# A change to a kernel

A Trainium2 kernel in raw Bass. Each change is traced through the code before it is run; then its result is given, and at the end why.

## The inputs

From the reference program:

~~~python
D_MODEL = 1024
BATCH = 1
SEQ = 256
DEPTH = 2
DEC_BATCH = 8
DEC_SEQ = 1
PAST_LEN = 2048
PAGE_SIZE = 128
GLA_HEADS = 4
GLA_DK = D_MODEL // 2 // GLA_HEADS
GLA_DV = D_MODEL // GLA_HEADS
GLA_RANK = 16
GLA_NORMALIZER = 16.0
GLA_CHUNK = 64
ATT_HEADS = 16
ATT_KV_HEADS = 4
ATT_DH = D_MODEL // ATT_HEADS
IDX_HEADS = 8
IDX_DH = 64
TOPK_MAX = 256
ATT_QBLK = 32
N_BUCKETS = 32
MAX_DISTANCE = 128
N_EXPERTS = 64
TOP_K = 8
N_GROUPS = 8
TOPK_GROUPS = 4
EXPERT_FF = 256
SHARED_FF = 256
ROUTE_SCALE = 2.5
MOE_BLK = 128
EPS = 1e-6
N_GLA_LAYERS = (DEPTH + 1) // 2
N_DSA_LAYERS = DEPTH // 2
kernel_name = 'gla_dsa_moe_hybrid_step'
~~~

The reference program's inputs, by name, type and shape:

~~~text
x_prompt: float32 [1, 256, 1024]
x_sample: float32 [8, 1, 1024]
c_prompt: float32 [1, 1024]
c_sample: float32 [8, 1024]
state_gla: float32 [1, 8, 4, 128, 256]
cache_k: float32 [1, 160, 128, 4, 64]
cache_v: float32 [1, 160, 128, 4, 64]
cache_idx_k: float32 [1, 160, 128, 64]
page_table: int32 [8, 16]
rel_bias: float32 [32, 16]
w_ada: float32 [2, 1024, 6144]
b_ada: float32 [2, 6144]
norm_mix: float32 [2, 1024]
norm_ffn: float32 [2, 1024]
norm_final: float32 [1024]
gla_w_in: float32 [1, 1024, 3088]
gla_w_g2: float32 [1, 16, 512]
gla_b_g2: float32 [1, 512]
gla_gnorm: float32 [1, 256]
gla_w_out: float32 [1, 1024, 1024]
dsa_w_in: float32 [1, 1024, 2120]
dsa_idx_ln_g: float32 [1, 64]
dsa_idx_ln_b: float32 [1, 64]
dsa_w_out: float32 [1, 1024, 1024]
moe_w_router: float32 [2, 1024, 64]
moe_router_bias: float32 [2, 64]
moe_w_gate: float32 [2, 64, 1024, 256]
moe_w_up: float32 [2, 64, 1024, 256]
moe_w_down: float32 [2, 64, 256, 1024]
shared_w_gate: float32 [2, 1024, 256]
shared_w_up: float32 [2, 1024, 256]
shared_w_down: float32 [2, 256, 1024]
~~~

## The kernel

This version passes the check below. Parts that the changes do not touch are left out, as marked.

~~~python
from contextlib import ExitStack
import math
import numpy as np
import concourse.bass as bass
from concourse import mybir
from concourse.bass import IndirectOffsetOnAxis, ds
F32 = mybir.dt.float32
BF16 = mybir.dt.bfloat16
I32 = mybir.dt.int32
U32 = mybir.dt.uint32
ALU = mybir.AluOpType
ACT = mybir.ActivationFunctionType
AX = mybir.AxisListType.X
P = 128
D = 1024
KT = D // P
SEQ, DEC = 256, 8
TOK = SEQ + DEC
TP = 3 * P
TT = 3
GH, GDK, GDV, CH = 4, 128, 256, 64
NE, TOPK, NG, TOPG, FF = 64, 8, 8, 4, 256
CAP = 64
NOV = 34
# ... lines 25 to 112 left out
    row = np.zeros(NDSAI, np.int32)
    for i, shift in enumerate(DIGITS[:-1]):
        row[7 * i:7 * i + 7] = np.arange(1, 8) << shift
    row[70] = 1
    return np.broadcast_to(row, (P, NDSAI)).copy()
VROW = {"mix": 0, "ffn": 16, "final": 32, "gnorm": 40, "bg2": 42, "lng": 46, "lnb": 47}
def build(nc, ins, outs):
    ctx = ExitStack()
    with ctx:
# ... lines 122 to 124 left out
        def S(name):
            if name not in sems:
                sems[name] = ctx.enter_context(nc.semaphore(name))
            return sems[name]
# ... lines 129 to 143 left out
        PS = ctx.enter_context(nc.psum_tensor("PS", [P, 8, 512], F32))
        cst = sb("cst", [P, NCONST])
        K = {k: cst[:, o:o + w] for k, (o, w) in CONST.items()}
        ring = sb("ring", [P, WS, 3, THIRD])
        xT = sb("xT", [P, KT, TOK])
        hT = sb("hT", [P, KT, TP])
        modT2 = sb("modT", [P, 2, 48, 9])
        modA = sb("modA", [P, KT, 9])
        cT = sb("cT", [P, KT, 32])
        vT = sb("vT", [P, 48])
        bT = sb("bT", [P, 96])
        rstd = sb("rstd", [P, TOK])
        mrow = sb("mrow", [P, 3 * 256])
        shT = sb("shT", [P, KT, TOK])
# ... lines 158 to 162 left out
        AW = 17088
        arena = sb("arena", [P, AW])
# ... lines 165 to 182 left out
        pe, dve, act, pool, sp = nc.tensor, nc.vector, nc.scalar, nc.gpsimd, nc.sync
        dv = Chain(dve, "dve_chain")
        ac = Chain(act, "act_chain")
        def bank(i, n=512):
            return PS[:, i, 0:n]
        def bc(ap, axis, n):
            ap = ap.unsqueeze(axis)
            shape = list(ap.shape)
            shape[axis] = n
            return ap.broadcast_to(shape)
# ... lines 193 to 210 left out
        def load_item(item, thirds):
# ... lines 212 to 214 left out
            for t, src in enumerate(thirds):
                dst = ring[:, s, t, :]
                if len(src.shape) == 3:
                    dst = dst.rearrange("p (k n) -> p k n", n=src.shape[2])
                sp.dma_start(dst, src).then_inc(S(f"slot_loaded{s}"), 16)
# ... lines 220 to 249 left out
        after = [(it_sh[0][0] + i) % WS for i in range(1, WS)]
# ... lines 251 to 282 left out
        def act_setup_loads():
# ... lines 284 to 286 left out
            act.dma_start(vrow[32:40, :], ins["norm_final"].rearrange("(k p) -> k p", p=P)).then_inc(S("setup_in"), 16)
# ... lines 288 to 320 left out
        def dve_setup():
# ... lines 322 to 324 left out
            dve.tensor_copy(ptx[0:DEC, :].rearrange("p (n r) -> p n r", r=8), bc(ptr[0:DEC, :], 2, 8)).then_inc(S("page_rep"), 1)
# ... lines 326 to 332 left out
            dv(dve.tensor_scalar(prow[:], PS[:, 1, 160:168], 8.0, K["row"], ALU.mult, ALU.add))
# ... lines 334 to 387 left out
        def act_ada_sum(u, b):
# ... lines 389 to 399 left out
            act.copy(mrow[:, c0:c0 + width // 4], PS[:, b, 0:width // 4]).then_inc(S("mod_rows"), 1)
        def dve_ada_unit(u, b):
# ... lines 402 to 404 left out
            dve.tensor_tensor(modT2[:, l, f0:f0 + 4 * n, :].rearrange("p (g j) c -> p j g c", j=n),
                              PS[:, b, 0:P * n].rearrange("p (j g c) -> p j g c", j=n, g=4)[:, :, :, 0:9],
                              bc(bT[:, 48 * l + f0:48 * l + f0 + 4 * n].rearrange("p (g j) -> p j g", j=n), 3, 9), ALU.add).then_inc(S("mod_T"), 1)
# ... lines 408 to 426 left out
        def act_late_rows(i, b, b2=None):
# ... lines 428 to 430 left out
            act.copy(late_rows(i)[:, 2, :], PS[:, b2 or b + 1, 0:256]).then_inc(S("mod_rows"), 1)
# ... lines 432 to 441 left out
        def dve_late(i, b, c0):
            dve.wait_ge(S("mod_fold"), i + 2)
            dve.tensor_tensor(modT2[:, 1, 6 * i:6 * i + 6, :], PS[:, b, c0:c0 + 96].rearrange("p (k c) -> p k c", c=16)[:, :, 0:9],
                              bc(bT[:, 48 + 6 * i:54 + 6 * i], 2, 9), ALU.add).then_inc(S("mod_T"), 1)
        norm_sq = arena[:, 0:KT * TOK].rearrange("p (k t) -> p k t", k=KT)
        XSQ = [0, 1, 9, 25, 33]
        COLS = [slice(0, P), slice(P, TOK)]
        def act_norm(n, sqbuf, b, between=None):
            if n % 2:
                for k in range(KT):
                    act.wait_ge(S("mix_added"), 8 * ((n - 1) // 2) + k + 1)
                    act.activation(sqbuf[:, k, :], xT[:, k, :], ACT.Square).then_inc(S("x_sq"), 1)
            elif n:
                for h in range(2):
                    for k in range(KT):
                        act.wait_ge(S("ffn_added"), 16 * (n // 2 - 1) + 8 * h + k + 1)
                        act.activation(sqbuf[:, k, COLS[h]], xT[:, k, COLS[h]], ACT.Square).then_inc(S("x_sq"), 1)
                for h in range(2):
                    act.wait_ge(S("x_ms"), n + (n // 2 - 1) + h + 1)
                    act.activation(rstd[:, COLS[h]], PS[:, b + h, COLS[h]], ACT.Sqrt, bias=K["eps"]).then_inc(S("x_rms"), 1)
                return
            else:
                act.wait_ge(S("x_new"), n + 1)
                act.activation(sqbuf[:], xT[:], ACT.Square).then_inc(S("x_sq"), 1)
            if between is not None:
                between()
            act.wait_ge(S("x_ms"), n + n // 2 + 1)
            act.activation(rstd[:], PS[:, b, 0:TOK], ACT.Sqrt, bias=K["eps"]).then_inc(S("x_rms"), 1)
        def pe_norm(n, sqbuf, b):
            if n:
                for h in range(2):
                    for k in range(KT):
                        pe.wait_ge(S("x_sq"), XSQ[n] + 8 * h + max(k, 3 * (1 - h)) + 1)
                        m = pe.matmul(PS[:, b + h, COLS[h]], K["ones1024"], sqbuf[:, k, COLS[h]], start=(k == 0), stop=(k == KT - 1))
                    m.then_inc(S("x_ms"), 1)
                return
            for k in range(KT):
                pe.wait_ge(S("x_sq"), XSQ[n] + (k + 1 if n else 1))
                m = pe.matmul(PS[:, b, 0:TOK], K["ones1024"], sqbuf[:, k, :], start=(k == 0), stop=(k == KT - 1))
            m.then_inc(S("x_ms"), 1)
        def pe_warm(n):
            for _ in range(n):
                pe.matmul(PS[:, 7, 0:256], K["ones1024"], cst[:, 0:256], start=True, stop=True)
# ... lines 485 to 489 left out
        def dve_rms(n):
            if n % 2 == 0 and n:
                for h in range(2):
                    dve.wait_ge(S("x_rms"), n + (n // 2 - 1) + h + 1)
# ... lines 494 to 496 left out
            dve.wait_ge(S("x_rms"), n + n // 2 + 1)
# ... lines 498 to 501 left out
        def dve_mod_scale(l, part):
            modT = modT2[:, l]
            scale = modT[:, 24 * part + 8:24 * part + 16, :]
# ... lines 505 to 529 left out
        def act_shift(n, l, part):
            shift = modT2[:, l, 24 * part:24 * part + 8, :]
            for k in range(KT):
                act.wait_ge(S("h_scaled"), KT * (n - 1) + k + 1)
                act.activation(hT[:, k, 0:SEQ], hT[:, k, 0:SEQ], ACT.Identity, bias=shift[:, k, 0:1]).then_inc(S("h_ready"), 1)
# ... lines 535 to 557 left out
        on = [ring[:, it_gout[0][0], 2, D * T:D * T + D] for T in range(2)] + [hT.rearrange("p k t -> p (k t)")[:, 2 * D:2 * D + GDV]]
# ... lines 559 to 736 left out
        def pe_out_proj(items, src, n):
            for k in range(KT):
# ... lines 739 to 747 left out
                m.then_inc(S("mix_out"), 1)
                if k >= 2:
                    pe_norm_tile(2 * n + 1, k - 2)
                if k % 4 == 3:
                    pe.wait_ge(S("mix_out"), 8 * n + k + 1)
# ... lines 753 to 755 left out
        def dve_out_proj(n):
# ... lines 757 to 760 left out
            for k in range(KT):
                dve.wait_ge(S("mix_out"), 8 * n + k + 1)
# ... lines 763 to 765 left out
        def dve_gla():
# ... lines 767 to 769 left out
            for m_ in range(16):
# ... lines 771 to 777 left out
                if m_ == 5:
# ... lines 779 to 783 left out
                    dve.tensor_tensor(d4, c4, c4[:, :, 31:32].broadcast_to([P, GH * 4, CH]), ALU.subtract).then_inc(S("gla_dve"), 1)
                if m_ == 9:
                    dve.wait_ge(S("exps"), 2)
                    dve.tensor_tensor(d4, c4, c4[:, :, 63:64].broadcast_to([P, GH * 4, CH]), ALU.subtract).then_inc(S("gla_dve"), 1)
# ... lines 788 to 816 left out
            for T in range(2):
                dve.wait_ge(S("gla_pe"), GP["att"] + T + 1)
                dve.scalar_tensor_tensor(out=attS[:, T, :, :], in0=bank(2 + T).rearrange("p (h t) -> p h t", h=GH),
                                         scalar=3e38, in1=bc(K["gmask"], 1, GH), op0=ALU.min, op1=ALU.mult).then_inc(S("gla_dve"), 1)
# ... lines 821 to 879 left out
        def act_gla():
# ... lines 881 to 886 left out
            act.activation(Lg, Lg, ACT.Ln, bias=K["ones"][:, 0:1], scale=1.0).then_inc(S("softplus"), 1)
# ... lines 888 to 890 left out
            act.activation(qe, dL, ACT.Exp, scale=-1 / 16).then_inc(S("exps"), 1)
            act.activation(ke, dL, ACT.Exp, scale=1 / 16).then_inc(S("exps"), 1)
            act.wait_ge(S("gla_dve"), GD["dE"] + 1)
            act.activation(dL, dL, ACT.Exp, scale=1 / 16).then_inc(S("exps"), 1)
            act.activation(cL, cL, ACT.Exp, scale=-1 / 16).then_inc(S("exps"), 1)
# ... lines 896 to 902 left out
            for T in range(TT):
# ... lines 904 to 906 left out
                if T < 2:
# ... lines 908 to 911 left out
                    act.activation(oms[:, 0:GH], oms[:, 0:GH], ACT.Sqrt, bias=K["eps"], scale=1 / GDV).then_inc(S("o_rms"), 1)
                else:
                    act.wait_ge(S("so"), DEC)
                    ac(act.activation(on[2], PS[:, 0, 0:GDV], ACT.Square, accum_out=oms[:, 0:1]))
                    act.activation(oms[:, 0:1], oms[:, 0:1], ACT.Sqrt, bias=K["eps"], scale=1 / GDV).then_inc(S("o_rms"), 1)
# ... lines 917 to 922 left out
        def pool_gla():
# ... lines 924 to 942 left out
            pool.dma_start(outs["gla_p"][0, 0].rearrange("h d v -> d h v"), Sst[1]).then_inc(S("out_pool"), 16)
# ... lines 944 to 946 left out
        def store_state(b):
            pool.wait_ge(S("sstate"), b + 1)
            pool.dma_start(outs["gla_s"][0, b].rearrange("h d v -> d h v"), sbuf[b % NS]).then_inc(S("sstate_out"), 16)
        tk = carver()
        tk.at[0] = KT * TOK
# ... lines 952 to 955 left out
        ysb = [tk(D) for _ in range(2)]
# ... lines 957 to 961 left out
        yw = arena[:, 0:3 * D // 2].bitcast(BF16).rearrange("p (c n) -> p c n", c=3)
        iot = tk(TOK)
        Sel = arena[:, tk.at[0]:tk.at[0] + 1344].bitcast(BF16).rearrange("p (t m n) -> p t m n", t=TT, m=7)
        s_, sel, c1, c2, msk, rep = (tk(TT, NE) for _ in range(6))
        gm = tk(24, 8)
        Mf, Wt = tk(TT, NE), tk(TT, NE)
        gs, rank = tk(24), tk(24)
        top8 = tk(TT, 8)
        wsum = tk(TT)
        Mb = tk(TT, NE, dt=BF16)
        Qall, Rall, Rres = tk(TT, NB), tk(TT, NB), tk(TT, NB)
        MV = tk(NB, TT, 5, dt=BF16)
        QT, RT = tk(TT, P), tk(TT, P)
# ... lines 975 to 983 left out
        mix8 = tk(KT, DEC)
        wv = tk(2)
        eT = arena[:, 0:TP]
        accS = xgT[0].rearrange("p k c -> p (k c)")[0:104, 0:256]
        wr = mrow[:, 0:KT * NE].rearrange("p (k e) -> p k e", k=KT)
        rb = mrow[:, 512:512 + NE]
        hrow_d = [nc.dram_tensor(f"h_rows{l}", (TOK, D), F32, kind="Internal").ap() for l in range(2)]
        PER = dict(route_w=32, logits=1, hrow_T=3, hrow_sb=3, route_exp=1, sh_gu=1, mask=1, place=1,
                   sh_h=1, nch=1, base=1, places=1, QR_T=1, OV=1,
                   over_T=1, sh_silu=1, hrow_out=48, acc=1, lists=7, sel=7, sel_used=7, sh_acc=1)
# ... lines 994 to 996 left out
        def M(l, name):
            return S(f"{name}_{l}")
# ... lines 999 to 1003 left out
        def load_expert(s, e, l, sem):
            for t, src in enumerate(expert_w(l, e)):
                dst = ring[:, s, t, :]
                if t == 2:
                    dst = dst.rearrange("p (k n) -> p k n", k=2)
                sp.dma_start(dst, src).then_inc(sem, 16)
        def sp_router(l):
# ... lines 1011 to 1014 left out
            sp.dma_start(wr, ins["moe_w_router"][l].rearrange("(k p) e -> p k e", p=P)).then_inc(S("route_w"), 16)
            sp.dma_start(rb, ins["moe_router_bias"][l:l + 1, :].broadcast_to([P, NE])).then_inc(S("route_w"), 16)
        def sp_moe(l):
            load_item(it_sh[l], [cols(ins["shared_w_gate"][l], 0), cols(ins["shared_w_up"][l], 0),
                                 ins["shared_w_down"][l].rearrange("(k p) n -> p k n", p=P)])
        def sp_experts_first(l):
            for u in range(WS):
# ... lines 1022 to 1027 stand in the diff
                    s = it_ex[l][u][0]
                    sp.wait_ge(M(l, "y"), i * WS + (u - WS + 1))
                    load_expert(s, i * WS + u, l, S(f"slot_loaded{s}"))
            sp.wait_ge(S("lists"), PER["lists"] * l + 7)
            n2 = sp.value_load(npr[0:1, 0:1], min_val=1, max_val=NOV // 2)
            with sp.Fori(0, n2) as i:
                later = (i + 31) >> 5
# ... lines 1035 to 1038 left out
            sp.wait_ge(M(l, "y"), n2 * 2 + NE)
# ... lines 1040 to 1044 left out
        def pe_route(l):
# ... lines 1046 to 1055 left out
            def turn_h(T):
                n = P if T < 2 else DEC
                for half in range(2):
                    for k in range(4):
                        m = pe.transpose(PS[0:n, 1 + 2 * T + half, k * P:(k + 1) * P], hT[:, 4 * half + k, T * P:T * P + n], K["ident"])
# ... lines 1061 to 1065 left out
            for T in range(TT):
                m = pe.transpose(PS[:, 7, T * NE:(T + 1) * NE], eT[0:NE, T * P:(T + 1) * P], K["ident"][0:NE, 0:NE])
# ... lines 1068 to 1084 left out
            for T in range(TT):
                for T2 in range(T + 1):
                    m = pe.matmul(PS[:, 1, T * NE:(T + 1) * NE], (triB if T2 == T else onesB)[:], Mb[:, T2, :], start=(T2 == 0), stop=(T2 == T))
            for T in range(TT):
# ... lines 1089 to 1199 left out
        def pe_body(l, i, n, h2, u, s, wsem, wval, over):
# ... lines 1201 to 1210 left out
            rows = xgT[0 if over else par]
            for k in range(KT):
                for half in range(2):
                    m = pe.matmul(PS[64 * half:64 * half + 64, 5, 0:256].rearrange("p (g n) -> p g n", g=2), rows[:, k, CAP * b:CAP * b + CAP],
# ... lines 1215 to 1225 left out
            pe.transpose(PS[:, 5, 256:384], hm[b], K["ident"]).then_inc(M(l, "th"), 1)
# ... lines 1227 to 1233 left out
            if not isinstance(n, int) or n >= 1:
                pe.wait_ge(M(l, "ysb"), n)
            for kk in range(2):
                for j in range(2):
                    m = pe.matmul(PS[64 * j:64 * j + 64, 7, :], hTt[b][:, kk * CAP:(kk + 1) * CAP],
                                  ring[:, s, 2, kk * D + 512 * j:kk * D + 512 * j + 512], start=(kk == 0), stop=(kk == 1), skip_group_check=True)
# ... lines 1240 to 1247 left out
        def main_and_overflow(eng, l, body, between=None):
# ... lines 1249 to 1257 left out
            n2 = eng.value_load(npr[0:1, 0:1], min_val=1, max_val=NOV // 2)
            with eng.Fori(0, n2) as i:
                for u in range(2):
                    body(i, i * 2 + (NE + u), i + NE // 2, u, True)
            return n2
        def pe_experts(l):
            def body(i, n, h2, u, over):
                s, first = it_ex[l][u]
                if over:
                    pe_body(l, i, n, h2, u, s, M(l, f"over_loaded{u}"), i * 48 + 48, over)
                else:
                    pe_body(l, i, n, h2, u, s, S(f"slot_loaded{s}"), i * 48 + 48 * first, over)
            pe_turn_half(l, 0, 0, 0, 0)
# ... lines 1271 to 1280 stand in the diff
            for k in range(KT):
                m = pe.transpose(PS[:, k // 4, P * (k % 4):P * (k % 4) + P], ysb[0][:, k * P:(k + 1) * P], K["ident"])
                if k % 4 == 3:
                    m.then_inc(S("acc_T"), 1)
            pe.wait_ge(S("acc_row1"), l + 1)
            for k in range(KT):
                q = slice(32 * (k // 2), 32 * (k // 2) + DEC)
                m = pe.transpose(PS[:, 4 + k // 2, DEC * (k % 2):DEC * (k % 2) + DEC], accS[q, P * (k % 2):P * (k % 2) + P], K["ident"][q, q])
            m.then_inc(S("acc_T"), 1)
            pe.wait_ge(S("acc_row0"), 2 * l + 2)
            for k in range(KT):
                m = pe.transpose(PS[:, 2 + k // 4, P * (k % 4):P * (k % 4) + P], ysb[1][:, k * P:(k + 1) * P], K["ident"])
                if k % 4 == 3:
                    m.then_inc(S("acc_T"), 1)
# ... lines 1295 to 1301 left out
        def dve_route(l):
# ... lines 1303 to 1305 left out
            dve.tensor_tensor_scan(iot, K["ones"].broadcast_to([P, TOK]), K["ones"].broadcast_to([P, TOK]), -1.0, ALU.mult, ALU.add)
            dve.tensor_copy(MV[:, :, :, 0], bc(K["pcol"].broadcast_to([P, TT]), 1, NB))
            for T in range(TT):
# ... lines 1309 to 1315 left out
            dv(dve.reciprocal(s_, s_))
            dv(dve.tensor_tensor(sel, s_, bc(rb, 1, TT), ALU.add))
# ... lines 1318 to 1324 left out
            dv(dve.tensor_tensor(v4(c1), bc(g3, 2, 8), bc(g3, 3, 8), ALU.is_gt))
            dv(dve.tensor_tensor(v4(c2), bc(g3, 2, 8), bc(g3, 3, 8), ALU.is_equal))
            dv(dve.tensor_tensor(c2, c2, bc(K["gtri"], 1, TT), ALU.mult))
# ... lines 1328 to 1330 left out
            dv(dve.tensor_tensor(f(msk).rearrange("p (g h) -> p g h", h=8), f(sel).rearrange("p (g h) -> p g h", h=8), bc(rank, 2, 8), ALU.add))
            for T in range(TT):
                ins_ = dve.max(top8[:, T, :], msk[:, T, :])
            dv(ins_)
            for T in range(TT):
# ... lines 1336 to 1340 left out
            dv(dve.reciprocal(wsum, wsum))
# ... lines 1342 to 1403 left out
        def dve_rows(l, par, m, j):
            q = slice(512 * j, 512 * j + 512)
            if j == 0:
                dve.wait_ge(M(l, "ysb"), m * 2 + 2)
# ... lines 1408 to 1410 left out
            dve.tensor_scalar(yw[:, 0, q], ysb[par][:, q], wv[:, par:par + 1], None, ALU.mult).then_inc(part, 1)
            dve.wait_ge(part, m * 6 + (3 * j + 1))
            dve.scalar_tensor_tensor(out=ysb[par][:, q], in0=ysb[par][:, q], scalar=wv[:, par:par + 1], in1=yw[:, 0, q], op0=ALU.mult, op1=ALU.subtract).then_inc(part, 1)
            dve.wait_ge(part, m * 6 + (3 * j + 2))
            dve.tensor_copy(yw[:, 1, q], ysb[par][:, q]).then_inc(part, 1)
            dve.wait_ge(part, m * 6 + (3 * j + 3))
            dve.tensor_tensor(yw[:, 2, q], ysb[par][:, q], yw[:, 1, q], ALU.subtract).then_inc(M(l, "split"), 1)
        def dve_experts(l):
            def body(i, n, h2, u, over):
                b = u % 2
                par = 1 if over else u // 2
                last = None if b or isinstance(h2, int) and h2 == 0 else h2 - 1
                if last is not None:
                    dve_rows(l, 1 if over else 1 - par, last, 0)
                dve.wait_ge(M(l, "sg"), n + 1)
                dve.tensor_tensor(hm[b], sg[b], PS[:, 5, P:2 * P], ALU.mult).then_inc(M(l, "hm"), 1)
                if b == 0:
                    if over:
                        dve_rows(l, 1, last, 1)
                    if not isinstance(h2, int) or h2 >= 2:
                        wait_alone(dve, M(l, "added"), h2 if over else h2 - 1)
                    dve.tensor_copy(wv[:, par:par + 1], LW[:, ds(h2, 1), 1])
                    dve.tensor_scalar(OH[par], iot, LW[:, ds(h2, 1), 0], None, ALU.is_equal).then_inc(M(l, "oh"), 1)
                    if last is not None and not over:
                        dve_rows(l, 1 - par, last, 1)
                if over and b == 1:
                    dve.wait_ge(M(l, "tx"), h2 * 2 + 4)
                    dve.tensor_copy(xgT[0][:, 4:8, :].rearrange("p k c -> p (k c)"), bank(6)).then_inc(M(l, "xgT"), 1)
                if isinstance(n, int):
                    if n in LIST_IN:
                        dve_list(l, LIST_IN[n])
                        if LIST_IN[n] not in (3, 6):
                            dve_sel(l, LIST_IN[n] + 1)
                    elif n == 3:
                        dve_over(l)
                        dve_sel(l, 4)
            n2 = main_and_overflow(dve, l, body)
            dve.tensor_scalar(OHw, iot, LW[:, ds(n2 + (NE // 2 - 1), 1), 0], LW[:, ds(n2 + (NE // 2 - 1), 1), 1], ALU.is_equal, ALU.mult).then_inc(S("oh_last"), 1)
            return n2
        def dve_combine(l, n2):
            dve.wait_ge(S("acc"), 3 * l + 1)
            dve.tensor_copy(accS, PS[0:104, 4, 0:256]).then_inc(S("acc_row1"), 1)
            turned = lambda T, k: PS[:, 2 * T + k // 4, P * (k % 4):P * (k % 4) + P]
            for k in range(KT):
                if k % 4 == 0:
                    dve.wait_ge(S("acc_T"), 5 * l + (k // 4 + 1))
                dve.scalar_tensor_tensor(out=xT[:, k, 0:P], in0=turned(0, k), scalar=modT2[:, l, 40 + k, 0:1], in1=xT[:, k, 0:P],
                                         op0=ALU.mult, op1=ALU.add).then_inc(S("ffn_added"), 1)
            dve.wait_ge(S("acc_T"), 5 * l + 3)
            for j in range(4):
                ins_ = dve.tensor_tensor(mix8[:, 2 * j:2 * j + 2, :], PS[:, 4 + j, 0:2 * DEC].rearrange("p (k t) -> p k t", t=DEC),
                                         modT2[:, l, 40 + 2 * j:42 + 2 * j, 1:9], ALU.mult)
            dv(ins_)
            dve.tensor_tensor(xT[:, :, SEQ:TOK], xT[:, :, SEQ:TOK], mix8, ALU.add)
            for k in range(KT):
                if k % 4 == 0:
                    dve.wait_ge(S("acc_T"), 5 * l + (k // 4 + 4))
                dve.scalar_tensor_tensor(out=xT[:, k, P:SEQ], in0=turned(1, k), scalar=modT2[:, l, 40 + k, 0:1],
                                         in1=xT[:, k, P:SEQ], op0=ALU.mult, op1=ALU.add).then_inc(S("ffn_added"), 1)
            dve.wait_ge(M(l, "gathered0"), (NE // 4 + 1) * 16)
            dve.wait_ge(M(l, "gathered1"), n2 * 16 + (NE // 4 + 1) * 16)
            dve.wait_ge(S("ffn_added"), 2 * KT * (l + 1))
            dve.sem_inc(S("x_new"), 1)
        def act_combine(l):
            act.wait_ge(S("acc"), 3 * l + 2)
            act.copy(ysb[0].rearrange("p (b n) -> p b n", b=2), PS[:, 0:2, :]).then_inc(S("acc_row0"), 1)
            act.wait_ge(S("acc"), 3 * l + 3)
            act.copy(ysb[1].rearrange("p (b n) -> p b n", b=2), PS[:, 2:4, :]).then_inc(S("acc_row0"), 1)
        def act_route(l):
            act.copy(eT[0:NE, TOK:TP], hT[0:NE, 0, TOK:TP])
            route_pe(act, l, "logits")
            act.activation(eT[0:NE, 0:TOK], PS[0:NE, 7, 192:192 + TOK], ACT.Exp, scale=-1.0).then_inc(S("route_exp"), 1)
            for T in range(TT):
                n = P if T < 2 else DEC
                route_pe(act, l, f"hrow_T{T}")
                act.copy(hrow[0:n, T, :], PS[0:n, 1 + 2 * T:3 + 2 * T, :].rearrange("p b n -> p (b n)")).then_inc(S("hrow_sb"), 1)
# ... lines 1487 to 1494 left out
        def act_experts(l):
            def body(i, n, h2, u, over):
# ... lines 1497 to 1502 left out
                act.copy(hTt[b], PS[:, 5, 256:384]).then_inc(M(l, "hT"), 1)
# ... lines 1504 to 1511 left out
                act.copy(ysb[par][q, 512:D], PS[CAP:P, 7, :]).then_inc(M(l, "ysb"), 1)
                if turns and not over:
                    evict_half(h2 + 1, into, 1)
            def evict_half(m, into, half):
                act.wait_ge(M(l, "tx"), m * 2 + (half + 1))
                act.copy(xgT[into][:, 4 * half:4 * half + 4, :].rearrange("p k c -> p (k c)"), bank(6)).then_inc(M(l, "xgT"), 1)
# ... lines 1518 to 1520 left out
        def pool_experts(l):
# ... lines 1522 to 1536 left out
            n2 = main_and_overflow(pool, l, body, all_lists)
            wait_alone(pool, M(l, "y"), n2 * 2 + NE)
        bias_d = nc.dram_tensor("bias_rows", (AH, 384), F32, kind="Internal").ap()
        ohb = arena[:, 12480:12864]
        relb = arena[:, 12864:12880]
        brw = arena[0:AH, 12880:12880 + 384]
        def act_bias_loads():
            act.dma_start(ohb[0:32, :], ins["onehot"]).then_inc(S("bias_in"), 16)
            act.dma_start(relb[0:32, :], ins["rel_bias"]).then_inc(S("bias_in"), 16)
        def pe_bias():
            pe.wait_ge(S("bias_in"), 32)
            pe.wait_ge(S("setup_taken"), 2)
            pe.matmul(PS[0:AH, 6, 0:384], relb[0:32, :], ohb[0:32, :], start=True, stop=True).then_inc(S("bias_mm"), 1)
# ... lines 1550 to 1616 left out
        KTs = [X3[:, 514 * i:514 * i + 514].rearrange("p (q n) -> p q n", q=2) for i in range(4)]
        DC = {k: mrow[:, o:o + w] for k, (o, w) in DSAC.items()}
        digs = mrow[:, NDSAC:NDSAC + NDSAI].bitcast(I32)
        slot_flat = lambda s: ring[:, s, :, :].rearrange("p t n -> p (t n)")
        raw = [slot_flat(hold_raw[0])[:, 2048 * u:2048 * u + 2048].rearrange("p (s n) -> p s n", s=2) for u in range(3)] + [raw6]
        Kg = slot_flat(hold_k[0])[:, 0:4096].rearrange("p (h b n) -> p h b n", h=2, b=DEC)
        Vg = slot_flat(hold_v[0])[:, 0:4096].rearrange("p (h b n) -> p h b n", h=2, b=DEC)
# ... lines 1624 to 1632 stand in the diff
            eng.wait_ge(S("dsa_dve"), DVE_STEP[name])
        def sp_dsa():
            s, n = it_dsa[0]
            src = w_dsa[:, 1536:2120].rearrange("(k p) n -> p k n", p=P)
            for k0, k1 in ((0, 3), (3, 6), (6, 8)):
                sp.dma_start(wide_a(s)[:, k0:k1, :], src[:, k0:k1, :]).then_inc(S(f"slot_loaded{s}"), 16)
# ... lines 1639 to 1646 left out
            sp.dma_start(mrow[:, 0:NDSAC], ins["dsac"]).then_inc(S("dsa_in"), 16)
            sp.dma_start(digs, ins["dsai"]).then_inc(S("dsa_in"), 16)
            for g in range(4):
                sp.dma_start(relb4[32 * g:32 * g + 32, :], ins["rel_bias"]).then_inc(S("dsa_in"), 16)
            sp_ada(1, [4])
            sp.wait_ge(S("bias_out"), 16)
            pe_at(sp, "chunk")
# ... lines 1654 to 1660 left out
        def pool_keys():
            rows = ins["cache_idx_k"][0].rearrange("a (r t) d -> (a r) (t d)", t=16)
            pool.wait_ge(S("setup_taken"), 2)
            for b in range(DEC):
                if b == 6:
                    pool.wait_ge(S("x_new"), 3)
                pool.indirect_dma_start(out=raw[b // 2][:, b % 2, :], out_offset=None, in_=rows,
                                        in_offset=IndirectOffsetOnAxis(ap=prow[:, b:b + 1], axis=0)).then_inc(S("keys_in"), 16)
        def pool_rows():
            rows = [ins[n][0].rearrange("a t h d -> (a t) (h d)") for n in ("cache_k", "cache_v")]
            dve_at(pool, "idx")
            for dst, src, name, hold in ((Kg, rows[0], "kg_in", hold_k), (Vg, rows[1], "vg_in", hold_v)):
                pool.wait_ge(S(f"slot_used{hold[0]}"), hold[1])
                for h in range(2):
                    for b in range(DEC):
                        pool.indirect_dma_start(out=dst[:, h, b, :], out_offset=None, in_=src,
# ... lines 1677 to 1711 left out
        def pe_dsa():
            pe_warm(7)
            for j in range(5):
                pe_tile(j)
                if j == 1:
                    pe.matmul(PS[:, 5, 0:TOK], K["blk64"], kiT, start=True, stop=True).then_inc(S("dsa_pe"), 1)
                elif j == 2:
                    dve_at(pe, "ki_sq")
                    pe.matmul(PS[:, 5, 0:TOK], K["blk64"], dsq, start=True, stop=True).then_inc(S("dsa_pe"), 1)
# ... lines 1721 to 1723 left out
            m.then_inc(S("dsa_pe"), 1)
# ... lines 1725 to 1731 left out
            m.then_inc(S("dsa_pe"), 1)
            dve_at(pe, "wi_sb")
            pe.wait_ge(S("dsa_in"), 16 * 6)
            for T in range(2):
                pe.transpose(PS[:, 4, 8 * T:8 * T + 8], wiT[0:IH, T * P:(T + 1) * P], K["ident"][0:IH, 0:IH])
            pe.matmul(PS[:, 4, 16:24], DC["e8"][0:IH, :], wiT[0:IH, SEQ:TOK], start=True, stop=True).then_inc(S("dsa_pe"), 1)
# ... lines 1738 to 1770 left out
            m.then_inc(S("dsa_pe"), 1)
# ... lines 1772 to 1780 left out
            m.then_inc(S("dsa_pe"), 1)
# ... lines 1782 to 1790 left out
            pe.matmul(PS[:, 0, 2:3], K["m16"], gteq[:, 0:1], start=True, stop=True).then_inc(S("dsa_pe"), 1)
# ... lines 1792 to 1801 left out
            m.then_inc(S("dsa_pe"), 1)
            def logits(it):
# ... lines 1804 to 1807 left out
                for g in range(4):
                    dst = PS[:, g // 2, 256 * (g % 2):256 * (g % 2) + 2 * P] if T else PS[:, it % 2, P * g:P * g + P]
# ... lines 1810 to 1851 left out
            pe.transpose(PS[0:DEC, 6, 128:192], kiT[0:64, SEQ:TOK], K["ident"][0:64, 0:64]).then_inc(S("dsa_pe"), 1)
            for it in range(2, 11):
                if it < 8:
                    logits(it)
                if it == 2:
                    pe.wait_ge(S("tok_rows"), 1)
# ... lines 1858 to 1867 left out
            m.then_inc(S("dsa_pe"), 1)
# ... lines 1869 to 1894 left out
            pe.matmul(PS[:, 0, 255:257], K["m16"], selm, start=False, stop=True, skip_group_check=True).then_inc(S("dsa_pe"), 1)
# ... lines 1896 to 1902 left out
            m.then_inc(S("dsa_pe"), 1)
            pe.matmul(PS[0:DEC, 3, 0:P], selfP, K["ident"], start=True, stop=True).then_inc(S("dsa_pe"), 1)
# ... lines 1905 to 1914 left out
            m.then_inc(S("dsa_pe"), 1)
# ... lines 1916 to 1921 left out
            m.then_inc(S("dsa_pe"), 1)
            pe.wait_ge(S("mix_in"), 2)
            pe_out_proj(it_dout, oT, 1)
        def dve_dsa():
# ... lines 1926 to 1931 left out
            dve.tensor_tensor(dsq, kiT, kiT, ALU.mult).then_inc(S("dsa_dve"), 1)
# ... lines 1933 to 1938 left out
            dve.tensor_scalar(kiT, kiT, vT[:, 46:47], vT[:, 47:48], ALU.mult, ALU.add).then_inc(S("dsa_dve"), 1)
            dve_at(dve, "ki_ln")
            pe_at(dve, "wi")
            dve.tensor_scalar(wiT[0:IH, :], PS[0:IH, 4, 0:TOK], IH ** -0.5, None, ALU.mult).then_inc(S("dsa_dve"), 1)
            dve.wait_ge(S("dsa_in"), 16 * 6)
# ... lines 1944 to 1949 left out
            ins_.then_inc(S("dsa_dve"), 1)
# ... lines 1951 to 1953 left out
            dve.sem_inc(S("dsa_dve"), 1)
# ... lines 1955 to 1995 left out
            dve.sem_inc(S("dsa_dve"), 1)
# ... lines 1997 to 2017 left out
            dve.tensor_scalar(eq_, Sc, ubitsf, None, ALU.is_equal, ALU.add, accum_out=gteq[:, 1:2]).then_inc(S("dsa_dve"), 1)
# ... lines 2019 to 2042 left out
            dve.sem_inc(S("dsa_dve"), 1)
# ... lines 2044 to 2052 left out
            for b in range(DEC):
                for h in range(2):
                    ins_ = dve.tensor_scalar(X3[:, 2048 + P * (8 * h + b):2048 + P * (8 * h + b) + P], PS[:, b, 130 * h:130 * h + P], DC["kslot"][:, h:h + 1], None, ALU.is_le, ALU.add, accum_out=pos[:, h, b:b + 1])
                if b == 3:
                    ins_.then_inc(S("dsa_dve"), 1)
# ... lines 2058 to 2060 left out
            dve.sem_inc(S("dsa_dve"), 1)
# ... lines 2062 to 2074 left out
            def normed(it):
# ... lines 2076 to 2079 left out
                dve.tensor_tensor(a, a, bc(rs[it % 2], 2, n), ALU.mult).then_inc(S("probs"), 1)
# ... lines 2081 to 2088 left out
            dve.tensor_tensor(OHt.rearrange("p h b n -> p (h b) n"), GE[:, :, 0:32], GE[:, :, 1:33], ALU.subtract).then_inc(S("dsa_dve"), 1)
            dve.tensor_tensor(RB.rearrange("p g (b h) -> p (g b) h", h=AH), bc(relb4, 1, 16), bc(DC["rbmask"], 2, AH), ALU.mult)
            dv(dve.memset(Qs, 0.0))
            for Pq in range(2):
                for r in range(2):
                    q = slice(64 * r, 64 * r + 64)
                    dst = Qs[q, Pq, :].rearrange("p (b x) -> p b x", x=144)[:, :, (2 * Pq + r) * 4:(2 * Pq + r) * 4 + 4]
                    ins_ = dve.tensor_copy(dst, qT[q, 4 * Pq:4 * Pq + 4, SEQ:TOK].rearrange("p g b -> p b g"))
            ins_.then_inc(S("dsa_dve"), 1)
# ... lines 2098 to 2100 left out
            dve.tensor_scalar(mxn[:, 3:4], mxn[:, 0:1], -(DH ** -0.5), None, ALU.mult).then_inc(S("dsa_dve"), 1)
# ... lines 2102 to 2104 left out
            dve.tensor_scalar(selfP, K["expt"], Sx[:, 256:257], None, ALU.mult).then_inc(S("dsa_dve"), 1)
            pe_at(dve, "pn")
            dve.tensor_copy(Pn[0:DEC, :], PS[0:DEC, 3, 0:P]).then_inc(S("dsa_dve"), 1)
            pe_at(dve, "so_done")
            for kv in range(KVH):
                dst = Osel.rearrange("p (b c d) -> p b c d", b=2, c=2)[:, :, 0]
# ... lines 2111 to 2116 left out
            dve.tensor_copy(copies[:, :, 1], copies[:, :, 0]).then_inc(S("dsa_dve"), 1)
# ... lines 2118 to 2122 left out
        def act_dsa():
            def evict(j):
                dst = [kiT] + [qiT[:, i] for i in range(4)] + [qT[:, i] for i in range(4)] + [kT[:, 0], kT[:, 1]] + [qT[:, i] for i in range(4, 8)] + [vTt[:, 0], vTt[:, 1]]
                act.wait_ge(S("dproj"), j + 1)
                act.copy(dst[j], PS[:, tile_bank(j), 0:TOK]).then_inc(S("dproj_act"), 1)
            for j in range(1, 5):
                evict(j)
                if j == 2:
                    pe_at(act, "ki_var")
                    act.activation(lrs, PS[:, 5, 0:TOK], ACT.Sqrt, bias=K["eps"]).then_inc(S("ki_rms"), 1)
            def key_relu(c):
                act.activation(Rl.rearrange("p (g r t) -> p t g r", r=8, t=16)[:, 4 * c:4 * c + 4], bank(c).rearrange("p (t g r) -> p t g r", t=4, r=8),
                               ACT.Relu, scale=IDH ** -0.5).then_inc(S("krelu"), 1)
            def relu(h):
# ... lines 2137 to 2139 left out
                act.activation(rl[h % 2], PS[:, h % 4, 0:384], ACT.Relu, scale=IDH ** -0.5).then_inc(S("relu"), 1)
            for h in range(4):
                relu(h)
            for c in range(4):
# ... lines 2144 to 2149 left out
                for u in (0, 1):
                    act.copy(KTc[c % 2][:, u, :], bank(4 + u)).then_inc(S("keys_act"), 1)
# ... lines 2152 to 2156 left out
            pe_at(act, "self")
            act.activation(rself, PS[:, 4, 0:1], ACT.Relu, scale=IDH ** -0.5).then_inc(S("krelu"), 1)
            def exps(it):
                n = P * (it // 4 + 1)
                act.wait_ge(S("nmax"), it + 1)
                for g in range(4):
                    a = A2[it % 3][:, g, 0:n]
                    ins_ = act.activation(a, a, ACT.Exp, bias=nm[it % 2][:, g:g + 1], accum_out=rs[it % 2][:, g:g + 1])
# ... lines 2165 to 2173 left out
            pe_at(act, "kv_T")
            act.copy(ktk, PS[:, 4, :].rearrange("p (t n) -> p t n", t=2))
            act.copy(vtk, PS[:, 5, :].rearrange("p (t n) -> p t n", t=2))
            act.copy(kitk, PS[:, 6, 0:P].rearrange("p (t n) -> p t n", t=2))
            act.copy(k8[0:DEC, :], PS[0:DEC, 7, 0:256])
            act.copy(v8[0:DEC, :], PS[0:DEC, 7, 256:512])
            act.copy(ki8[0:DEC, :], PS[0:DEC, 6, 128:192]).then_inc(S("tok_rows"), 1)
            tokv = lambda t: t[0, 0].rearrange("(t p) h d -> p t (h d)", p=P)
            kv_out = ((tokv(outs["k_p"]), ktk), (tokv(outs["v_p"]), vtk), (outs["ki_p"][0, 0].rearrange("(t p) d -> p t d", p=P), kitk),
                             (outs["k_s"][0, :, 0].rearrange("b h d -> b (h d)"), k8[0:DEC, :]), (outs["v_s"][0, :, 0].rearrange("b h d -> b (h d)"), v8[0:DEC, :]),
                      (outs["ki_s"][0, :, 0], ki8[0:DEC, :]))
            def probs_out(it):
# ... lines 2186 to 2189 left out
                act.copy(PTs[it % 2][:, 0:T + 1].rearrange("p s g t -> p s (g t)"), PS[:, 4 + 2 * (it % 2):5 + 2 * (it % 2) + T, :]).then_inc(S("p_T_sb"), 1)
            def mixed_out(T):
                act.wait_ge(S("pv"), 4 * T + 4)
                act.copy(oT[:, :, T * P:(T + 1) * P], PS[:, 2:4, :].rearrange("p b (f t) -> p (b f) t", t=P)).then_inc(S("att_o_sb"), 1)
            act.wait_ge(S("tok_rows"), 1)
            for it in range(2, 10):
# ... lines 2196 to 2200 left out
                if it in (3, 4, 5):
                    for dst, src in kv_out[2 * it - 6:2 * it - 4]:
                        act.dma_start(dst, src).then_inc(S("kv_out"), 16)
            act_late_rows(6, 0, 4)
            mixed_out(1)
            pe_at(act, "ohb")
            act.copy(OHb.rearrange("p h g n -> p (h g n)"), bank(1)).then_inc(S("ohb_sb"), 1)
            for b in range(DEC):
                act.wait_ge(S("krow_T"), b + 1)
                if b >= 4:
                    act.wait_ge(S("klogit"), b - 3)
                act.copy(KTs[b % 4][:, :, 0:256], bank(4 + (b + 1) % 4).rearrange("p (q n) -> p q n", q=2))
                act.copy(KTs[b % 4][:, :, 256], kT[:, :, SEQ + b]).then_inc(S("krow_sb"), 1)
            dve_at(act, "snmax")
            act.activation(Sx[:, 0:257], PS[:, 0, 0:257], ACT.Exp, bias=mxn[:, 3:4], scale=DH ** -0.5, accum_out=mxn[:, 1:2]).then_inc(S("sexp"), 1)
# ... lines 2216 to 2255 stand in the diff
        def _(sp_):
            sp_setup()
            sp_ada(0, range(2))
            sp_ada_head()
            sp_gla()
            sp_router(0)
# ... lines 2262 to 2275 left out
        def _(pe_):
# ... lines 2277 to 2280 left out
            pe_norm(0, norm_sq, 3)
# ... lines 2282 to 2285 left out
            pe_ada_turn(0, 2)
            pe_gla()
            pe_route(0)
            pe_experts(0)
            pe_combine(0)
            pe_norm(2, norm_sq, 0)
# ... lines 2292 to 2300 stand in the diff
            dve.sem_inc(S("setup_taken"), 1)
            dve.sem_inc(S("x_new"), 1)
            dve_bias()
            dve_rms_all(0)
            dve_ada_unit(0, 2)
            dve.wait_ge(S("mod_T"), 1)
            dve_mod_scale(0, 0)
            dve_modulate(0, 0)
            dve_gla()
            dve_out_proj(0)
            dve_norm(1, 0, 1, 0)
            dve_route(0)
            dve_combine(0, dve_experts(0))
            dve_norm(2, 1, 0, 0)
            dve_dsa()
# ... lines 2316 to 2323 stand in the diff
            act_norm(0, norm_sq, 3)
            act_ada_sum(0, 0)
            act_gla()
            act_norm(1, norm_sq, 1)
            act_shift(1, 0, 1)
            act_route(0)
            act_experts(0)
            act_combine(0)
            act_norm(2, norm_sq, 0)
            act_shift(2, 1, 0)
            act_dsa()
            act_norm(3, norm_sq, 1)
            act_shift(3, 1, 1)
# ... lines 2337 to 2344 stand in the diff
            pool_bias()
            pool_gla()
            pool.wait_ge(S("out_pool"), 16)
            pool_experts(0)
            pool_keys()
            pool_rows()
            pool_experts(1)
_INS = ["x_prompt", "x_sample", "c_prompt", "c_sample", "state_gla", "cache_k", "cache_v", "cache_idx_k", "page_table",
        "rel_bias", "w_ada", "b_ada", "norm_mix", "norm_ffn", "norm_final", "gla_w_in", "gla_w_g2", "gla_b_g2",
        "gla_gnorm", "gla_w_out", "dsa_w_in", "dsa_idx_ln_g", "dsa_idx_ln_b", "dsa_w_out", "moe_w_router",
        "moe_router_bias", "moe_w_gate", "moe_w_up", "moe_w_down", "shared_w_gate", "shared_w_up", "shared_w_down"]
_OUTS = [("y_p", (1, SEQ, D)), ("y_s", (DEC, 1, D)), ("gla_p", (1, 1, GH, GDK, GDV)), ("gla_s", (1, DEC, GH, GDK, GDV)),
         ("k_p", (1, 1, SEQ, KVH, DH)), ("v_p", (1, 1, SEQ, KVH, DH)), ("ki_p", (1, 1, SEQ, IDH)),
         ("k_s", (1, DEC, 1, KVH, DH)), ("v_s", (1, DEC, 1, KVH, DH)), ("ki_s", (1, DEC, 1, IDH))]
def kernel(**inputs):
# ... lines 2360 to 2364 left out
    arrays, ins, outs = {}, {}, {}
    for name in _INS:
        a = _np.ascontiguousarray(inputs[name])
        arrays[f"in_{name}"] = a
        ins[name] = nc.dram_tensor(f"in_{name}", a.shape, _mybir.dt.from_np(a.dtype), kind="ExternalInput").ap()
    arrays["in_consts"] = constants()
    ins["consts"] = nc.dram_tensor("in_consts", (P, NCONST), F32, kind="ExternalInput").ap()
    arrays["in_dsac"] = dsa_constants()
    ins["dsac"] = nc.dram_tensor("in_dsac", (P, NDSAC), F32, kind="ExternalInput").ap()
    arrays["in_dsai"] = dsa_digits()
    ins["dsai"] = nc.dram_tensor("in_dsai", (P, NDSAI), I32, kind="ExternalInput").ap()
    arrays["in_onehot"] = distance_onehot()
    ins["onehot"] = nc.dram_tensor("in_onehot", (32, 384), F32, kind="ExternalInput").ap()
    for name, shape in _OUTS:
        outs[name] = nc.dram_tensor(f"out_{name}", shape, F32, kind="ExternalOutput").ap()
    build(nc, ins, outs)
    r = _run(nc, [arrays], core_ids=[0])
    return tuple(r.results[0][f"out_{name}"] for name, _ in _OUTS)
~~~

## The check

Each version is built for the chip and then run in the instruction-level simulator with its race detector on. The run must end, and the outputs must be finite and agree with the reference within bounds. A version can fail by a data race, a semaphore race, a deadlock, NaN or inf, wrong values, a read of memory that it has not written, or a refusal by the build. The simulator fills memory that was never written with NaN and refuses most reads of bytes that still belong to an earlier tile.

## Change 1, to the kernel above

~~~diff
--- before.py
+++ after.py
@@ -1022,6 +1022,8 @@
                 s, n = it_ex[l][u]
                 sp.wait_ge(S(f"slot_used{s}"), prior[it_ex[l][u]])
                 load_expert(s, u, l, S(f"slot_loaded{s}"))
+                if l and u == 2:
+                    sp_final_weight()
         def sp_experts(l):
             with sp.Fori(1, NE // WS) as i:
                 for u in range(WS):
@@ -1271,10 +1273,14 @@
             pe_turn_half(l, 0, 0, 0, 1)
             n2 = main_and_overflow(pe, l, body, lambda: pe_bank6(l, WS * apart))
             pe.wait_ge(M(l, "xgT"), n2 * 2 + (NE + 2))
+            if l:
+                pe_gates()
             wait_alone(pe, M(l, "ysb"), n2 * 2 + NE)
             pe.wait_ge(S("oh_last"), l + 1)
             pe_add(OHw, [ysb[1]], (4,)).then_inc(S("acc"), 1)
             pe_add(OHw, [ysb[1]], (0, 1)).then_inc(S("acc"), 1)
+            if l:
+                pe_final_rows(0)
             pe_add(OHw, [ysb[1]], (2, 3)).then_inc(S("acc"), 1)
         def pe_combine(l):
             pe.wait_ge(S("acc_row0"), 2 * l + 1)
@@ -1624,9 +1630,10 @@
         def steps(*names):
             return {n: i + 1 for i, n in enumerate(names)}
         PE_STEP = steps("ki_mean", "ki_var", "wi", "qi_both", "w_turn", "self", "chunk", "prefix", "picked", "kv_T",
-                        "ohb", "slogit", "p_turn", "pn", "so_done", "osel_T", "rows0", "rows1", "rows2")
+                        "ohb", "slogit", "p_turn", "pn", "so_done", "osel_T", "gates", "t8", "xr0", "ms8", "xr1", "rows8")
         DVE_STEP = steps("ki_sq", "ki_ln", "wi_sb", "Qidx", "B", "S", "gteq", "oh", "four_picked", "idx", "oht", "Qs", "snmax", "sprob",
-                         "pn_sb", "osel", "final0", "final1", "row1")
+                         "pn_sb", "osel", "x8", "gated0", "x0", "fin8", "x1", "out0", "out1")
+        ACT_STEP = {n: i + 2 for i, n in enumerate(("gate_sb", "sq8", "rms8", "rms0", "row8", "rms1"))}
         def pe_at(eng, name):
             eng.wait_ge(S("dsa_pe"), PE_STEP[name])
         def dve_at(eng, name):
@@ -2216,40 +2223,96 @@
             pe_at(act, "p_turn")
             act.copy(PT.rearrange("p h c -> p (h c)"), PS[:, 2, 0:256]).then_inc(S("pt_sb"), 1)
             act.wait_ge(S("kv_out"), 96)
-        fin = arena[:, 2112:2112 + KT * TOK].rearrange("p (k t) -> p k t", k=KT)
-        orow = [arena[:, 4400 + D * i:4400 + D * (i + 1)] for i in range(3)]
-        def dve_final():
-            for h in range(2):
-                dve.wait_ge(S("x_rms"), 6 + h)
-                dv(dve.reciprocal(rstd[:, COLS[h]], rstd[:, COLS[h]]))
+        wrow = shT.rearrange("p k t -> p (k t)")[:, 0:D]
+        grow = ysb[0]
+        xnew = [arena[:, D * i:D * i + D] for i in range(2)]
+        row8 = arena[0:DEC, 2112:2112 + D]
+        orow = [arena[:, 5216 + D * i:5216 + D * i + D] for i in range(2)]
+        x8 = xT[:, :, SEQ:TOK]
+        sq8 = arena[:, 3136:3136 + 64].rearrange("p (k t) -> p k t", t=DEC)
+        fin8 = arena[:, 2048:2048 + 64].rearrange("p (k t) -> p k t", t=DEC)
+        r8, r0 = rstd[:, 0:DEC], [rstd[:, DEC + i:DEC + i + 1] for i in range(2)]
+        gate8 = modT2[:, 1, 40:48, 1:9]
+        def sp_final_weight():
+            sp.wait_ge(S("mix_out"), 16)
+            sp.dma_start(wrow, ins["norm_final"].rearrange("(o n) -> o n", o=1).broadcast_to([P, D])).then_inc(S("dsa_in"), 16)
+        def pe_gates():
+            for k in range(KT):
+                m = pe.matmul(PS[:, 5 + k // 4, P * (k % 4):P * (k % 4) + P], modT2[:, 1, 40 + k, 0:1].broadcast_to([P, P]), K["ident"], start=True, stop=True)
+            m.then_inc(S("dsa_pe"), 1)
+        def pe_old_rows(T, b):
+            for k in range(KT):
+                m = pe.transpose(PS[:, b + k // 4, P * (k % 4):P * (k % 4) + P], xT[:, k, T * P:(T + 1) * P], K["ident"])
+            m.then_inc(S("dsa_pe"), 1)
+        def pe_final_rows(T):
+            if T == 0:
+                pe.wait_ge(S("acc_row1"), 2)
                 for k in range(KT):
-                    ins_ = dve.scalar_tensor_tensor(out=fin[:, k, COLS[h]], in0=xT[:, k, COLS[h]], scalar=vT[:, 32 + k:33 + k], in1=rstd[:, COLS[h]], op0=ALU.mult, op1=ALU.mult)
-                ins_.then_inc(S("dsa_dve"), 1)
-            dve.wait_ge(S("dsa_pe"), PE_STEP["rows1"])
-            dve.tensor_copy(orow[1], PS[:, 4:6, :].rearrange("p b n -> p (b n)")).then_inc(S("dsa_dve"), 1)
+                    q = slice(32 * (k // 2), 32 * (k // 2) + DEC)
+                    m = pe.transpose(PS[:, 7, DEC * k:DEC * k + DEC], accS[q, P * (k % 2):P * (k % 2) + P], K["ident"][q, q])
+                m.then_inc(S("dsa_pe"), 1)
+                pe.wait_ge(S("tok_rows"), ACT_STEP["gate_sb"])
+                pe_old_rows(0, 5)
+                return
+            pe.wait_ge(S("tok_rows"), ACT_STEP["sq8"])
+            for k in range(KT):
+                m = pe.matmul(PS[:, 4, 0:DEC], K["ones1024"], sq8[:, k, :], start=(k == 0), stop=(k == KT - 1))
+            m.then_inc(S("dsa_pe"), 1)
+            dve_at(pe, "gated0")
+            pe_old_rows(1, 0)
+            dve_at(pe, "fin8")
+            for k in range(KT):
+                m = pe.transpose(PS[0:DEC, 5 + k // 4, P * (k % 4):P * (k % 4) + P], fin8[:, k, :], K["ident"])
+            m.then_inc(S("dsa_pe"), 1)
+        def dve_final(n2):
+            dve.wait_ge(S("acc"), 4)
+            dve.tensor_copy(accS, PS[0:104, 4, 0:256]).then_inc(S("acc_row1"), 1)
+            pe_at(dve, "t8")
+            dv(dve.tensor_tensor(mix8, PS[:, 7, 0:KT * DEC].rearrange("p (k t) -> p k t", t=DEC), gate8, ALU.mult))
+            dve.tensor_tensor(x8, x8, mix8, ALU.add).then_inc(S("dsa_dve"), 1)
+            dve.wait_ge(S("acc"), 5)
+            dve.wait_ge(S("tok_rows"), ACT_STEP["gate_sb"])
+            rows = lambda b: PS[:, b:b + 2, :].rearrange("p b n -> p (b n)")
+            dve.tensor_tensor(xnew[0], rows(0), grow, ALU.mult).then_inc(S("dsa_dve"), 1)
+            dve_at(dve, "gated0")
+            pe_at(dve, "xr0")
+            dve.tensor_tensor(xnew[0], xnew[0], rows(5), ALU.add).then_inc(S("dsa_dve"), 1)
+            dve.wait_ge(S("tok_rows"), ACT_STEP["rms8"])
+            dv(dve.reciprocal(r8, r8))
+            dv(dve.tensor_tensor(fin8, x8, bc(r8, 1, KT), ALU.mult))
+            dve.tensor_tensor(fin8, fin8, bc(vT[:, 32:40], 2, DEC), ALU.mult).then_inc(S("dsa_dve"), 1)
+            dve.wait_ge(S("acc"), 6)
+            dv(dve.tensor_tensor(xnew[1], rows(2), grow, ALU.mult))
+            pe_at(dve, "xr1")
+            dve.tensor_tensor(xnew[1], xnew[1], rows(0), ALU.add).then_inc(S("dsa_dve"), 1)
+            dve.wait_ge(S("dsa_in"), 16 * 7)
+            for T in range(2):
+                dve.wait_ge(S("tok_rows"), ACT_STEP[f"rms{T}"])
+                dv(dve.reciprocal(r0[T], r0[T]))
+                dve.scalar_tensor_tensor(out=orow[T], in0=xnew[T], scalar=r0[T], in1=wrow, op0=ALU.mult, op1=ALU.mult).then_inc(S("dsa_dve"), 1)
+            dve.wait_ge(M(1, "gathered0"), (NE // 4 + 1) * 16)
+            dve.wait_ge(M(1, "gathered1"), n2 * 16 + (NE // 4 + 1) * 16)
         def act_final():
-            for T in (0, 2):
-                n = P if T < 2 else DEC
-                act.wait_ge(S("dsa_pe"), PE_STEP[f"rows{T}"])
-                act.copy(orow[T][0:n, :], PS[0:n, 2 + 2 * T:4 + 2 * T, :].rearrange("p b n -> p (b n)")).then_inc(S("tok_rows"), 1)
-        def pe_final():
-            pe_warm(6)
-            for T in range(TT):
-                n = P if T < 2 else DEC
-                if T < 2:
-                    pe.wait_ge(S("dsa_dve"), DVE_STEP[f"final{T}"])
-                for k in range(KT):
-                    m = pe.transpose(PS[0:n, 2 + 2 * T + k // 4, (k % 4) * P:(k % 4 + 1) * P], fin[:, k, T * P:T * P + n], K["ident"])
-                m.then_inc(S("dsa_pe"), 1)
+            pe_at(act, "gates")
+            act.copy(grow, PS[:, 5:7, :].rearrange("p b n -> p (b n)")).then_inc(S("tok_rows"), 1)
+            dve_at(act, "x8")
+            act.activation(sq8, x8, ACT.Square).then_inc(S("tok_rows"), 1)
+            pe_at(act, "ms8")
+            act.activation(r8, PS[:, 4, 0:DEC], ACT.Sqrt, bias=K["eps"]).then_inc(S("tok_rows"), 1)
+            for T in range(2):
+                dve_at(act, f"x{T}")
+                ac(act.activation(orow[1], xnew[T], ACT.Square, accum_out=r0[T]))
+                act.activation(r0[T], r0[T], ACT.Sqrt, bias=K["eps"], scale=1 / D).then_inc(S("tok_rows"), 1)
+                if T == 0:
+                    pe_at(act, "rows8")
+                    act.copy(row8, PS[0:DEC, 5:7, :].rearrange("p b n -> p (b n)")).then_inc(S("tok_rows"), 1)
         def sp_final():
-            for T in range(TT):
-                n = P if T < 2 else DEC
-                if T == 1:
-                    sp.wait_ge(S("dsa_dve"), DVE_STEP["row1"])
-                else:
-                    sp.wait_ge(S("tok_rows"), 2 + T // 2)
-                dst = outs["y_p"][0, T * P:(T + 1) * P, :] if T < 2 else outs["y_s"][:, 0, :]
-                sp.dma_start(dst, orow[T][0:n, :]).then_inc(S("y_out"), 16)
+            dve_at(sp, "out0")
+            sp.dma_start(outs["y_p"][0, 0:P, :], orow[0]).then_inc(S("y_out"), 16)
+            sp.wait_ge(S("tok_rows"), ACT_STEP["row8"])
+            sp.dma_start(outs["y_s"][:, 0, :], row8).then_inc(S("y_out"), 16)
+            dve_at(sp, "out1")
+            sp.dma_start(outs["y_p"][0, P:2 * P, :], orow[1]).then_inc(S("y_out"), 16)
             sp.wait_ge(S("y_out"), 48)
             sp.wait_ge(S("kv_out"), 96)
         @block.sync
@@ -2292,9 +2355,7 @@
             pe_dsa()
             pe_route(1)
             pe_experts(1)
-            pe_combine(1)
-            pe_norm(4, norm_sq, 0)
-            pe_final()
+            pe_final_rows(1)
         @block.vector
         def _(dve_):
             dve_setup()
@@ -2316,8 +2377,7 @@
             dve_out_proj(1)
             dve_norm(3, 1, 1, 0)
             dve_route(1)
-            dve_combine(1, dve_experts(1))
-            dve_final()
+            dve_final(dve_experts(1))
         @block.scalar
         def _(act_):
             act_setup()
@@ -2337,8 +2397,6 @@
             act_late_rows(7, 5)
             act_route(1)
             act_experts(1)
-            act_combine(1)
-            act_norm(4, norm_sq, 0)
             act_final()
         @block.gpsimd
         def _(pool_):
~~~

### Trace

1. The diff, in order.
   - `sp_experts_first`: for l=1, u=2, one extra DMA into `wrow` (part of `shT`), on `dsa_in`.
   - `pe_experts`: for l=1, `pe_gates()` (banks 5, 6) after the `xgT` wait, and `pe_final_rows(0)` (bank 7, then banks 5, 6) between two `pe_add` calls.
   - `PE_STEP`, `DVE_STEP`, new `ACT_STEP`: step numbers on `dsa_pe`, `dsa_dve`, `tok_rows`.
   - Final stage: `dve_final(n2)`, `act_final`, `sp_final`, `pe_final_rows` replace combine, norm 4 and the old final. Buffers include `grow`, `xnew`, `row8`, `orow`, `sq8`, `fin8`, columns of `rstd`, and `accS`.
   - Engine blocks: the layer-1 combine and `pe_norm(4)`/`act_norm(4)` calls go.

2. Counts on `dsa_pe`. The names after "osel_T" are gates, t8, xr0, ms8, xr1, rows8. PE increments in `pe_gates`, then the accS transposes, `pe_old_rows(0, 5)`, the `ones1024` matmuls, `pe_old_rows(1, 0)`, and the `fin8` transposes. Six names match six increments in order.

3. Counts on `dsa_dve`. After "osel": x8, gated0, x0, fin8, x1, out0, out1. `dve_final` increments on the `x8` add, the `xnew[0]` product, the `xnew[0]` add, the second `fin8` product, the `xnew[1]` add, and the two `orow` writes. They match.

4. Counts on `tok_rows`. `act_dsa` gives 1. Then `grow` 2, `sq8` 3, `r8` 4, `r0[0]` 5, `row8` 6, `r0[1]` 7. `ACT_STEP` starts at 2 with the names in that order, so every wait is on its own increment.

5. `dsa_in`. Can the new DMA satisfy the older wait for 96? The old increments are dsac, dsai and four `relb4` copies, six times 16. The new DMA is issued after `sp.wait_ge(S("mix_out"), 16)`, and `mix_out` 16 comes at the end of `pe_out_proj(it_dout, oT, 1)`, after PE's own wait for 96. DVE's wait for 96 precedes the results that PE needs there. The new DMA makes 112, which is what `16 * 7` asks. Closed. Other uses of `shT` in layer 1 are left out.

6. `acc`: three per layer. Layer 1 gives 4 after bank 4, 5 after banks 0 and 1, 6 after banks 2 and 3. `dve_final` waits for 4, 5, 6 in the matching places. `acc_row1` reaches 2, which `pe_final_rows(0)` awaits. The removed `acc_T`, `acc_row0` and norm-4 increments lose their waits with them, and `pool.wait_ge(S("x_new"), 3)` comes before layer 1's experts.

7. Deadlock on the loop of waits? PE gives acc 4 and 5, then needs `acc_row1` 2, which needs only acc 4. Then it needs `gate_sb`, which needs only "gates". PE then does banks 2, 3. `sq8` needs x8, which needs t8. "gated0" needs acc 5 and `gate_sb`. "fin8" needs `rms8`, which needs ms8, issued earlier by PE. The chain runs forward; no cycle.

8. `pe_gates` values: the stationary operand is the gate column broadcast to 128 columns, the moving one is the identity, so out[m,n] = gate[n]. Banks 5 and 6 then hold the gate of feature 128k+n on every row. That is right for row-major data. Bank 6 is free, since `xgT` at n2*2+NE+2 counts its evictions. Bank 5's last printed reader is the `hTt` copy, whose result PE's last expert matmuls need; the wait between them is left out.

9. `grow = ysb[0]`. Does a DVE read remain? Overflow uses `par` 1 only. The last `dve_rows` on slot 0 is for pair 30, during pair 31, before the overflow loop. DVE's `xgT` increments come in that loop and PE awaits them. Closed.

10. Bank reuse later. `pe_old_rows(0, 5)` overwrites banks 5, 6 after `gate_sb`, the only read. `pe_old_rows(1, 0)` overwrites banks 0, 1 after "gated0". `sq8`'s sums go to bank 4, after x8, so after `accS` was copied out. The `fin8` transposes reuse banks 5, 6 after "fin8", which follows DVE's "x0" read in order. These closures hold.

11. The accS transposes. New lines:
   `q = slice(32 * (k // 2), 32 * (k // 2) + DEC)`
   `m = pe.transpose(PS[:, 7, DEC * k:DEC * k + DEC], accS[q, P * (k % 2):P * (k % 2) + P], K["ident"][q, q])`
   For k=0,1 the operands start at partition 0; k=2,3 at 32; k=4,5 at 64; k=6,7 at 96. The contraction is 8 rows, so these are four different row tiles of the array. The outputs are 128 partitions of bank 7, columns 0:8, 8:16, up to 56:64. Does anything keep the row tiles apart? No wait stands between the eight transposes.

12. Compare the removed call's form, still in `pe_combine`: `PS[:, 4 + k // 2, DEC * (k % 2):...]`. There each row tile has its own bank: 4, 5, 6, 7. The Trainium skill's page "PSUM — Partial Sum Buffer" says different row tiles cannot access the same bank at the same time, that software must keep them apart, and that two TensorE writes from different row tiles of one tiling mode into one bank and quadrant raise the collision error at 4 or more columns. Disjoint columns do not help. Here 8 columns, all four quadrants and one bank are shared.

13. Can queue order save it? The skill's page "TensorE: Matmul & The Clock Gate" says matmuls start and end in program order, but that matmuls on different row groups run concurrently, with starts about 4 ns apart. So k=1 (rows 0) and k=2 (rows 32) overlap while both write bank 7. The suspicion stands: a PSUM bank conflict at k=1 to k=2, again at 3 to 4 and 5 to 6.

14. Remaining places. `orow[1]` serves as scratch for ACT's Square at T=0, before the `gathered` waits, now at the end of `dve_final`. `orow` covers arena columns 5216 to 7264; the offsets of `ysb` and of the gather buffers are left out, so overlap is undecided. `orow[1]`'s final write waits for `rms1`, after ACT's last scratch use.

15. Weighing. Semaphore numbers, wait order and arithmetic hold. The one printed fault is step 11: four row tiles into bank 7 with nothing between them, where the earlier form used four banks. It is the same on every schedule. Step 14 is only possible and would be of the same kind. The forecast is a data race, as a PSUM bank conflict among the `t8` transposes; the doubt is whether the check models row tiles on one engine.

Verdict before the run: it fails with a data race (chance of passing: 35 in 100).

### Result

The version failed with a data race.

~~~text
PsumBankConflict: PSUM bank conflict (core 0): PE WRITE(PS) and the earlier PE WRITE(PS) both use PSUM bank 7, partitions 0-31, and nothing orders them: the earlier instruction is PE instruction #7062 and engine PE is only synchronized with PE instructions through #7058. PSUM collision: two Tensor Engine matmuls from different row tiles (stationary operands at SBUF partitions 0 and 32, tiling mode 32x128) write the same PSUM bank quadrant (partitions 0-127 and 0-127) without ordering. The PE array runs different row tiles of one tiling mode concurrently; on trn2 this is NRT error 1004 (PSUM_COLLISION) at 4 or more fp32 columns per matmul and silently wrong sums at 1-2 columns.
Prior Instruction I-4557 :  PE Matmult out=[dt.float32@PS_set+3592:[[4096, 128], [1, 8]]] in=[dt.float32@cst_set:[[1599, 8], [1, 8]], dt.float32@arena_set+5344:[[17088, 8], [1, 128]]] start_tensor_calc=True stop_tensor_calc=True is_transpose=True tile_size=(32, 128) tile_position=(0, 0) 
Current Instruction I-4558 :  PE Matmult out=[dt.float32@PS_set+3600:[[4096, 128], [1, 8]]] in=[dt.float32@cst_set+51200:[[1599, 8], [1, 8]], dt.float32@arena_set+552032:[[17088, 8], [1, 128]]] start_tensor_calc=True stop_tensor_calc=True is_transpose=True tile_size=(32, 128) tile_position=(32, 0) 
~~~

## Trying a fix

Step 11 found this. PS+3592 is bank 7, column 8: k=1, tile (0, 0). PS+3600 is k=2, tile (32, 0). Both write bank 7 unordered. The same boundary recurs at k=3/4 and k=5/6, so each needs a completion wait between its two row tiles.

~~~diff
--- before.py
+++ after.py
@@ -2250,5 +2250,9 @@
                 for k in range(KT):
                     q = slice(32 * (k // 2), 32 * (k // 2) + DEC)
+                    if k and k % 2 == 0:
+                        pe.wait_ge(S("acc_T"), 5 + k // 2)
                     m = pe.transpose(PS[:, 7, DEC * k:DEC * k + DEC], accS[q, P * (k % 2):P * (k % 2) + P], K["ident"][q, q])
+                    if k % 2 and k < KT - 1:
+                        m.then_inc(S("acc_T"), 1)
                 m.then_inc(S("dsa_pe"), 1)
                 pe.wait_ge(S("tok_rows"), ACT_STEP["gate_sb"])
~~~

Layer 0 leaves acc_T at 5, and layer 1 no longer uses it. Transposes k=1, 3 and 5 raise it to 6, 7 and 8, and PE waits for each before the next row tile. The dsa_pe increment at k=7 stays, so no step moves. Bank 7 keeps its layout. The new count risk is small; a hidden arena overlap from step 14 is the larger doubt. Chance of passing: 73 in 100.

The patched version passed the check.

The pass confirms that the three waits, each on completed transposes, cure the fault: no two row tiles now write bank 7 unordered. The patched version was not run on a chip. It gives up the overlap between those row tiles and nothing else of the change. That `acc_T` stands at 5 after layer 0 follows from the printed increments, 2, 1 and 2.

## Why change 1 failed

The deciding rule is in the skill's page on PSUM and in the message: writes from different row tiles of one tiling mode to one bank and quadrant need an order between them, and disjoint columns give none. Before the change, `4 + k // 2` in `pe_combine` gave each row tile its own bank, so no wait was needed. A chip would be harmed: these writes are wide enough for the measured collision error.

The trace in hindsight. The forecast was right, and steps 11 to 13 decided it. Step 15's doubt, whether the check models row tiles on one engine, is settled: it does. Steps 5, 8, 9 and 14 rest partly on left-out lines: the rest of `sp_dsa`, the waits around bank 5, the remaining loop bodies and the arena offsets. For step 14 the message adds that `accS`, hence `xgT[0]`, starts at arena column 5216, as `orow[0]` does. The patched version leaves the `gathered` waits and the scratch use of `orow[1]` as they were and passes, so the check found no second fault there.

To carry over. When PE outputs that had a bank each are packed into one PSUM bank and share a quadrant there, check each stationary operand's start partition: different row tiles of one tiling mode need separate banks, or an ordering wait or an explicit drain between them, whatever columns they write.
